# A change to a kernel

A Trainium2 kernel in raw Bass. Each change is traced through the code before it is run; then its result is given, and at the end why.

## The inputs

From the reference program:

~~~python
D_MODEL = 1024
BATCH = 1
SEQ = 512
DEPTH = 2
CTX_LEN = 256
GRID_W = 64
HEAD_DIM = 64
A_HEADS = 6
A_KV_HEADS = 2
B_HEADS = 6
B_KV_HEADS = 2
C_GROUPS = 4
C_GROUP_DIM = 64
A_Q = A_HEADS * HEAD_DIM
A_KV = A_KV_HEADS * HEAD_DIM
B_Q = B_HEADS * HEAD_DIM
B_KV = B_KV_HEADS * HEAD_DIM
C_WIDTH = C_GROUPS * C_GROUP_DIM
MIX_WIDTH = A_Q + B_Q + C_WIDTH
D_IN = A_Q + 2 * A_KV + B_Q + 2 * B_KV + C_WIDTH
WINDOW = 128
BLOCK = 128
D_FF = 2816
ROPE_THETA = 10000.0
NORM_EPS = 1e-6
N_MOD = 9
NEG_INF = -1e30
kernel_name = "hybrid_window_axial_fourier_macaron_dit"
_drawn_inputs = setup_inputs
def setup_inputs(seed: int = 0) -> dict:
    key = jax.random.key(seed)
    ks = jax.random.split(key, 24)
    f32 = jnp.float32
    nrm = lambda k, shape, s: jax.random.normal(k, shape, f32) * s
    gain = lambda k, shape: 1.0 + 0.02 * jax.random.normal(k, shape, f32)
    D, L = DEPTH, D_MODEL
    return {
        'x': nrm(ks[0], (BATCH, SEQ, D_MODEL), 1.0),
        'c': nrm(ks[1], (BATCH, D_MODEL), 1.0),
        'ctx': nrm(ks[2], (BATCH, CTX_LEN, D_MODEL), 1.0),
        'c_ctx': nrm(ks[3], (D_MODEL,), 1.0),
        'w_ada': nrm(ks[4], (D, L, N_MOD * L), 0.5 * L ** -0.5),
        'b_ada': nrm(ks[5], (D, N_MOD * L), 0.01),
        'g_ffn1': gain(ks[6], (D, L)),
        'g_mix': gain(ks[7], (D, L)),
        'g_ffn2': gain(ks[8], (D, L)),
        'w_in': nrm(ks[9], (D, L, D_IN), L ** -0.5),
        'g_qn': gain(ks[10], (D, HEAD_DIM)),
        'g_kn': gain(ks[11], (D, HEAD_DIM)),
        'sink': nrm(ks[12], (D, A_HEADS), 0.5),
        'w_four': nrm(ks[13], (D, C_GROUPS, C_GROUP_DIM, C_GROUP_DIM), C_GROUP_DIM ** -0.5),
        'w_out': nrm(ks[14], (D, MIX_WIDTH, L), MIX_WIDTH ** -0.5),
        'w1_gate': nrm(ks[15], (D, L, D_FF), L ** -0.5),
        'w1_up': nrm(ks[16], (D, L, D_FF), L ** -0.5),
        'w1_down': nrm(ks[17], (D, D_FF, L), D_FF ** -0.5),
        'w2_gate': nrm(ks[18], (D, L, D_FF), L ** -0.5),
        'w2_up': nrm(ks[19], (D, L, D_FF), L ** -0.5),
        'w2_down': nrm(ks[20], (D, D_FF, L), D_FF ** -0.5),
        'g_final': gain(ks[21], (L,)),
    }
def setup_inputs(seed=0):
    import zlib
    import numpy as np
    out = dict(_drawn_inputs(seed))
    spreads = {}
    factors = {'ctx': 2.857,
     'b_ada': 5.073,
     'g_ffn1': 8.0,
     'g_mix': 8.0,
     'g_ffn2': 8.0,
     'g_qn': 8.0,
     'g_kn': 8.0,
     'sink': 8.0,
     'g_final': 2.748}
    for name, (base, spread) in spreads.items():
        noise = np.random.default_rng([zlib.crc32(name.encode()), seed]).standard_normal(out[name].shape)
        drawn = base * np.exp(spread * noise) if base else spread * noise
        out[name] = __import__('jax').numpy.asarray(drawn.astype(out[name].dtype))
    for name, factor in factors.items():
        out[name] = (out[name] * factor).astype(out[name].dtype)
    return out
~~~

## The kernel

This version passes the check below. Parts that the changes do not touch are left out, as marked.

~~~python
from contextlib import ExitStack
import numpy as np
import concourse.bass as bass
from concourse import mybir
F32 = mybir.dt.float32
F32R = mybir.dt.float32r
BF16 = mybir.dt.bfloat16
ALU = mybir.AluOpType
ACT = mybir.ActivationFunctionType
AX = mybir.AxisListType
P = 128
D_MODEL, SEQ, CTX, DEPTH, D_FF = 1024, 512, 256, 2, 2816
GRID_W, HD, N_MOD = 64, 64, 9
NORM_EPS, NEG_INF, ROPE_THETA = 1e-6, -1e30, 10000.0
TOK = SEQ + CTX
KD = D_MODEL // P
NF = D_FF // P
GROUPS = 2
GF = NF // GROUPS
W_IN_TILES, W_OUT_TILES = 12, 8
FFN_TILES = 2 * NF + GROUPS * KD
SCALE = float(HD) ** -0.5
ADA_COLS = 384
ADA_UNITS = N_MOD * D_MODEL // ADA_COLS
UNITS_PER_STAGE = ADA_UNITS // 3
FIRST_UNITS = 6
UC = ADA_COLS // P
MODC = N_MOD * KD
KB, QB, KA, QA, VA, VB, UF = 0, (1, 2, 3), 4, (5, 6, 7), 8, 9, (10, 11)
ROPED = 8
P_RING, LAG = 4, 3
def w_in_width(layer, j):
    return TOK if layer < DEPTH - 1 or j in (VA, VB, KA, KB) else SEQ
def spans(width):
    return [(0, SEQ), (SEQ, TOK)] if width == TOK else [(0, SEQ)]
class Plan:
    def __init__(self):
# ... lines 38 to 41 left out
        for layer in range(DEPTH):
# ... lines 43 to 77 left out
def score_tiles(layer):
    blocks = 6 if layer < DEPTH - 1 else 4
    return [(b, kv, q, g) for b in range(2) for kv in range(2) for q in range(blocks) for g in range(3)]
def key_blocks(branch, q):
    if q >= 4:
        return []
    return list(range(max(0, q - 1), min(3, q + 1) + 1)) if branch == 0 else [0, 1, 2, 3]
def build(nc, x_t, ctx_t, c_cols, w_ada, b_ada, gains, g_final, qk_gain, sink, w_in, w_four, w_out,
# ... lines 86 to 89 left out
    with ctx:
        sem_of = {}
        def sem(name):
            sem_of[name] = ctx.enter_context(nc.semaphore(name))
            return sem_of[name]
        at = [nc.sbuf_base + 31 & ~31]
        def sb(name, shape, dt=F32, offset=None):
            size = int(np.prod(shape[1:])) * (2 if dt == BF16 else 4)
            if offset is None:
                offset = at[0]
                at[0] += size + 31 & ~31
            return nc.alloc_sbuf_tensor_at(name, shape, dt, offset=offset)
# ... lines 102 to 107 left out
        ones = sb("ones", [P, P])
        head_ones = sb("head_ones", [P, P])
        ident = sb("ident", [P, P])
# ... lines 111 to 125 left out
        vec_gate = sb("vec_gate", [P, 2, KD])
        row_max = sb("row_max", [P, 2])
        neg_max = sb("neg_max", [P, 4])
        row_sum = sb("row_sum", [P, 4])
        sink_exp = sb("sink_exp", [P, 4])
        row_tot = sb("row_tot", [P, 2])
        row_inv = sb("row_inv", [P, 4])
        acc = sb("acc", [P, TOK])
        rstd = sb("rstd", [P, TOK])
        work = at[0]
        room = nc.sbuf_usable_end - work
        ah = sb("ah", [P, GF, TOK], F32R, work)
        al = sb("al", [P, GF, TOK], F32R, work + 33792)
# ... lines 139 to 148 left out
        v2 = sb("v2", [P, 2, 6, 2 * P], F32R, work)
# ... lines 150 to 157 left out
        pos_lat = sb("pos_lat", [P, 2, 4, SEQ], F32, work + 55296)
        pos_ctx = sb("pos_ctx", [P, 2, 2, CTX], F32, work + 71680)
        v1 = sb("v1", [P, 6, 2, 2 * P], F32, work + 75776)
        four = sb("four", [P, 2, 2 * P], F32, work + 88064)
        wf = sb("wf", [P, 2, P], F32, work + 90112)
        k2 = sb("k2", [P, 2, 2, TOK], F32R, work + 12288)
        q2 = sb("q2", [P, 2, 3, TOK], F32R, work + 24576)
        prob = sb("prob", [P, P_RING, TOK], F32, work + 43008)
        pth = sb("pth", [P, 2, 6, 3 * P], F32R, work + 55296)
        ptl = sb("ptl", [P, 2, 6, 3 * P], F32R, work + 73728)
        corr = acc[:].rearrange("p (s n) -> p s n", s=2)
        osum = rstd[:].rearrange("p (s n) -> p s n", s=2)
        scratch = nc.dram_tensor("qk_parts", [8, 2, P, TOK], F32).ap()
        ring = [ctx.enter_context(nc.psum_tensor(f"ring{i}", [P, 1024], F32)) for i in range(2)]
        side = ctx.enter_context(nc.psum_tensor("side", [P, 1024], F32))
        bank = [ctx.enter_context(nc.psum_tensor(f"bank{i}", [P, 512], F32)) for i in range(2)]
# ... lines 174 to 183 left out
        ada_row_mm, ada_row_read, first_turned = sem("ada_row_mm"), sem("ada_row_read"), sem("first_turned")
        gate_ready = sem("gate_ready")
        silu_done, prod_done, ahi_done, alo_done = sem("silu_done"), sem("prod_done"), sem("ahi_done"), sem("alo_done")
        resid_done, sq_done, acc_done, ssq_ready = sem("resid_done"), sem("sq_done"), sem("acc_done"), sem("ssq_ready")
        std_done, rstd_ready, vec_ready = sem("std_done"), sem("rstd_ready"), sem("vec_ready")
        t1_ready, mod_done, x_ready = sem("t1_ready"), sem("mod_done"), sem("x_ready")
        tab_loaded, wf_zeroed, wf_loaded = sem("tab_loaded"), sem("wf_zeroed"), sem("wf_loaded")
        evac_done, four_mm, four_ready = sem("evac_done"), sem("four_mm"), sem("four_ready")
        v_turned, vhi_done, v_ready = sem("v_turned"), sem("vhi_done"), sem("v_ready")
        f1_done, v1_even, v1_odd = sem("f1_done"), sem("v1_even"), sem("v1_odd")
        f2_done = sem("f2_done")
        bn_done, bstd_done, brstd_done, unorm_done = sem("bn_done"), sem("bstd_done"), sem("brstd_done"), sem("unorm_done")
        sqh_done, rot_done, rope_done, qhi_done, qlo_done = sem("sqh_done"), sem("rot_done"), sem("rope_done"), sem("qhi_done"), sem("qlo_done")
        stored = [sem("stored_even"), sem("stored_odd")]
        stack_loaded = [sem("stack_loaded_even"), sem("stack_loaded_odd")]
        sc_done, max_done, nm_ready, exp_done = sem("sc_done"), sem("max_done"), sem("nm_ready"), sem("exp_done")
        tot_done, inv_ready, pn_ready = sem("tot_done"), sem("inv_ready"), sem("pn_ready")
        sink_exp_done = sem("sink_exp_done")
        p_turned, pth_done, pt_ready, pv_done = sem("p_turned"), sem("pth_done"), sem("pt_ready"), sem("pv_done")
        corr_done, osum_done, ohi_done, mix_ready = sem("corr_done"), sem("osum_done"), sem("ohi_done"), sem("mix_ready")
        fhi_done = sem("fhi_done")
        out_ready, out_stored = sem("out_ready"), sem("out_stored")
        CONSTS = 11
        def slot_free(eng, r, i=None, first=0):
            if r < 2:
                return
            name, value = plan.release[r - 2]
            if i is None:
                eng.wait_ge(sem_of[name], value)
            else:
                step = plan.release[r][1] - value
                assert plan.release[r][0] == name
                eng.wait_ge(sem_of[name], (i - first) * step + value)
        def tile_sizes(s):
            return ([KD] * (W_IN_TILES + W_OUT_TILES) if s["kind"] == "mix"
                    else ([KD] * 2 * GF + [GF] * KD) * GROUPS)
        NK = [nk for s in stages for nk in tile_sizes(s)]
        N_TILES = len(NK)
        def mix_counts(layer):
            before = sum(2 + len(score_tiles(l)) // 3 for l in range(layer))
            per = len(score_tiles(layer)) // 6
            return before + 2, before + 2 + per, before + 2 + 2 * per
        block = ctx.enter_context(nc.Block())
        @block.sync
        def _(sp):
            sp.dma_start(cond[:], c_cols).then_inc(const_loaded, 16)
            sp.dma_start(bias_ada[:], b_ada).then_inc(const_loaded, 16)
            for u in range(FIRST_UNITS):
                if u >= 4:
                    sp.wait_ge(ada_row_mm, u - 3)
                sp.dma_start(ada_first[u % 4][:], w_ada[u]).then_inc(ada_first_loaded[u % 4], 16)
                if u == 3:
                    sp.dma_start(h[:, :, 0:SEQ], x_t).then_inc(h_loaded, 16)
                    sp.dma_start(h[:, :, SEQ:TOK], ctx_t).then_inc(h_loaded, 16)
                    for dst, src in ((gain, gains), (gain_final, g_final), (qkg, qk_gain), (sinks, sink),
                                     (chan, dft_chan)):
                        sp.dma_start(dst[:], src).then_inc(more_loaded, 16)
            def load_w(t, slot, src, nk):
                if not isinstance(t, int) or t >= 2:
                    sp.wait_ge(wlo_ready, t - 1)
                sp.dma_start(raw[:, slot, 0:nk * P], src).then_inc(w_loaded[slot], 16)
            def load_ada(u):
                if not isinstance(u, int) or u > 0:
                    sp.wait_ge(ada_lat_done, u * KD)
                    sp.wait_ge(ada_prod_done, u * KD)
                sp.dma_start(ada_buf[:], w_ada[u + FIRST_UNITS]).then_inc(ada_loaded, 16)
            for s in stages:
                layer, n = s["layer"], s["n"]
                if s["kind"] == "mix":
                    load_w(s["t"], 0, w_in[layer, 0], KD)
                    load_w(s["t"] + 1, 1, w_in[layer, 1], KD)
                    sp.wait_ge(x_ready, KD * (n + 1))
                    sp.dma_start(rope_tab[:], rope).then_inc(tab_loaded, 16)
                    sp.dma_start(pos_lat[:], dft_lat).then_inc(tab_loaded, 16)
                    sp.dma_start(pos_ctx[:], dft_ctx).then_inc(tab_loaded, 16)
                    sp.wait_ge(wf_zeroed, layer + 1)
                    for g in range(4):
                        a = HD * (g % 2)
                        sp.dma_start(wf[a:a + HD, g // 2, a:a + HD], w_four[layer, g]).then_inc(wf_loaded, 16)
                    def store(q):
                        width = w_in_width(layer, q)
                        sp.wait_ge(qlo_done, 8 * layer + q + 1)
                        sp.dma_start(scratch[q, 0, :, 0:width], qkh[:, q % 2, 0:width].bitcast(F32)).then_inc(stored[q % 2], 16)
                        sp.dma_start(scratch[q, 1, :, 0:width], qkl[:, q % 2, 0:width].bitcast(F32)).then_inc(stored[q % 2], 16)
                    def load_stack(z):
# ... lines 269 to 274 left out
                        if z >= 2:
                            sp.wait_ge(sc_done, s["scores"] + len(s["tiles"]) // 4 * (z - 1))
                        rows = slice(kv * HD, kv * HD + HD)
                        for half in range(2):
                            part = slice(half * HD, half * HD + HD)
                            sp.dma_start(k2[part, slot, :, :].bitcast(F32),
                                         scratch[KA if branch == 0 else KB, :, rows, :].rearrange("x p c -> p x c")).then_inc(stack_loaded[slot], 16)
                            sp.dma_start(q2[part, slot, :, 0:width].bitcast(F32),
                                         scratch[chunks, half, rows, 0:width].rearrange("g p c -> p g c")).then_inc(stack_loaded[slot], 16)
                    for j in range(2, W_IN_TILES):
                        load_w(s["t"] + j, j % 2, w_in[layer, j], KD)
                        if 5 <= j:
                            store(j - 5)
                    load_w(s["t"] + 12, 0, w_out[layer, 0], KD)
                    store(7)
                    load_stack(0)
                    load_stack(1)
                    load_w(s["t"] + 13, 1, w_out[layer, 1], KD)
# ... lines 293 to 328 left out
        def _(pool):
# ... lines 330 to 347 left out
            def ada_ctx(u):
                for k in range(1, KD):
                    pool.wait_ge(ada_prod_done, u * KD + k + 1)
                    if k == 1:
                        if not isinstance(u, int) or u > 0:
                            pool.wait_ge(ada_turned, u)
                        pool.tensor_tensor(ada_acc[:, 1], ada_tmp[:, 0], ada_tmp[:, 1], ALU.add).then_inc(ada_ctx_done, 2)
                    else:
                        pool.wait_ge(ada_ctx_done, u * KD + k)
                        pool.tensor_tensor(ada_acc[:, 1], ada_acc[:, 1], ada_tmp[:, k % 2], ALU.add).then_inc(ada_ctx_done, 1)
            def sum_squares(n, width):
                for d in range(KD - 1):
                    pool.wait_ge(sq_done, KD * n + d + 1)
                    if d == 0:
                        if n > 0:
                            pool.wait_ge(ssq_ready, n)
                        pool.tensor_copy(acc[:, 0:width], sq[:, 0, 0:width]).then_inc(acc_done, 1)
                    else:
                        pool.wait_ge(acc_done, (KD - 1) * n + d)
                        pool.tensor_tensor(acc[:, 0:width], acc[:, 0:width], sq[:, d % 2, 0:width], ALU.add).then_inc(acc_done, 1)
            sum_squares(0, TOK)
            for s in stages:
                layer, n, ow = s["layer"], s["n"], s["out_width"]
                if s["kind"] == "mix":
                    pool.wait_ge(x_ready, KD * (n + 1))
                    pool.memset(wf[:], 0.0).then_inc(wf_zeroed, 1)
                    pool.wait_ge(tab_loaded, 48 * (layer + 1))
                    for q in range(8):
                        g, sl, width = 8 * layer + q, q % 2, w_in_width(layer, q)
                        pool.wait_ge(rot_done, g + 1)
                        if q >= 2:
                            pool.wait_ge(qlo_done, g - 1)
                        if width == TOK:
                            pool.tensor_copy(roped[:, sl, SEQ:TOK], un[:, sl, SEQ:TOK])
                        pool.tensor_tensor(rot[:, sl], rot[:, sl], rope_tab[:, 1], ALU.mult).then_inc(rope_done, 1)
                        pool.wait_ge(rope_done, 2 * g + 1)
                        pool.tensor_tensor(roped[:, sl, 0:SEQ], rot[:, sl], ucos[:, sl], ALU.add).then_inc(rope_done, 1)
                    for i, (b, kv, q, g) in enumerate(s["tiles"]):
                        si = s["scores"] + i
                        lo = SEQ - P * len(key_blocks(b, q))
                        pool.wait_ge(inv_ready, si + 1)
                        pool.tensor_scalar(prob[:, i % P_RING, lo:TOK], prob[:, i % P_RING, lo:TOK], row_inv[:, i % 4:i % 4 + 1], None,
                                           ALU.mult).then_inc(pn_ready, 1)
                    sum_squares(n + 1, ow)
                    continue
                for g in range(GROUPS):
                    u0, nu = plan.ada.get((n, g), (0, 0))
                    if nu:
                        if u0 == 0:
# ... lines 397 to 400 left out
        def act_w_in(act, s, split_hi):
# ... lines 402 to 404 left out
            def round_qk(q):
                width = w_in_width(layer, q)
                act.wait_ge(rope_done, 2 * (q0 + q) + 2)
                if q0 + q >= 2:
                    act.wait_ge(stored[q % 2], 32 * ((q0 + q) // 2))
                act.activation(qkh[:, q % 2, 0:width], roped[:, q % 2, 0:width], ACT.Copy).then_inc(qhi_done, 1)
            def head_std(j):
                width = w_in_width(layer, j)
                act.wait_ge(bn_done, 4 * layer + j - KB + 1)
                if 4 * layer + j - KB >= 1:
                    act.wait_ge(unorm_done, 4 * layer + j - KB)
                act.activation(rstd[:, 0:width], side[:, 0:width], ACT.Sqrt, bias=eps[:], scale=1.0 / HD).then_inc(bstd_done, 1)
            def round_values(b):
                for half, (a, n_) in enumerate(((0, 4), (4, 2))):
                    act.wait_ge(v_turned, 4 * layer + 2 * b + half + 1)
                    for kv, col in ((0, 0), (1, 3 * HD)):
                        last = act.activation(v2[:, b, a:a + n_, col:col + HD],
                                              bank[half][:, 0:n_ * P].rearrange("p (n f) -> p n f", f=P)[:, :, kv * HD:kv * HD + HD], ACT.Copy)
                    last.then_inc(vhi_done, 1)
# ... lines 424 to 452 left out
        def act_fourier(act, layer):
            for blk in (0, 2, 4):
                act.wait_ge(f1_done, 6 * layer + blk + 1)
                act.activation(v1[:, blk].rearrange("p c n -> p (c n)"), bank[0][:, 0:4 * P], ACT.Copy).then_inc(v1_even, 1)
            for c in range(2):
                wd = w_in_width(layer, UF[0])
                act.wait_ge(f2_done, 2 * layer + c + 1)
                act.activation(xh[:, 6 + c, 0:wd], side[:, 0:wd], ACT.Copy).then_inc(fhi_done, 1)
        @block.scalar
        def _(act):
            def split_hi(t, slot, nk):
                if isinstance(t, int):
                    act.wait_ge(w_loaded[slot], 16 * (t // 2 + 1))
                else:
                    act.wait_ge(w_loaded[slot], (t + (2 - slot)) * 8)
                if not isinstance(t, int) or t >= 2:
                    act.wait_ge(mm_done, t - 1)
                act.activation(whi[:, slot, 0:nk * P], raw[:, slot, 0:nk * P], ACT.Copy).then_inc(whi_ready, 1)
            def ada_products(u, ks):
                if ks[0] == 0:
                    act.wait_ge(ada_loaded, (u + 1) * 16)
                for k in ks:
                    if not isinstance(u, int) or u * KD + k >= 2:
                        act.wait_ge(ada_ctx_done, u * KD + (k - 1))
                    act.activation(ada_tmp[:, k % 2], ada_buf[:, k], ACT.Copy, scale=scond[:, 1, k:k + 1]).then_inc(ada_prod_done, 1)
            def square(n, d, width):
                if d >= 2:
                    act.wait_ge(acc_done, (KD - 1) * n + d - 1)
                act.activation(sq[:, d % 2, 0:width], h[:, d, 0:width], ACT.Square).then_inc(sq_done, 1)
# ... lines 482 to 514 left out
            for s in stages:
                layer, n, width, ow = s["layer"], s["n"], s["width"], s["out_width"]
                t = s["t"]
                if s["kind"] == "mix":
                    act_w_in(act, s, split_hi)
                    tiles = s["tiles"]
                    for i in range(len(tiles) + LAG + 6):
                        if i == 2:
                            act_fourier(act, layer)
                        if i < len(tiles):
# ... lines 525 to 532 left out
                            act.activation(prob[:, i % P_RING, lo:TOK], ring[(s["r"] + W_IN_TILES + i) % 2][:, lo:TOK], ACT.Exp,
                                           bias=neg_max[:, i % 4:i % 4 + 1], scale=SCALE,
                                           accum_out=row_sum[:, i % 4:i % 4 + 1]).then_inc(exp_done, 1)
                            if b == 0:
                                sc = 6 * layer + 3 * kv + g
# ... lines 538 to 540 left out
                        if 0 <= j < len(tiles):
                            b, kv, q, g = tiles[j]
                            sj, tr = s["scores"] + j, (s["scores"] + j) // 3
                            nb = len(key_blocks(b, q)) + 2
                            act.wait_ge(p_turned, sj + 1)
                            if g == 0 and j // 3 >= 2:
                                act.wait_ge(pv_done, tr - 1)
                            act.activation(pth[:, j // 3 % 2, 0:nb, g * P:(g + 1) * P],
                                           side[:, 0:nb * P].rearrange("p (n q) -> p n q", q=P), ACT.Copy).then_inc(pth_done, 1)
                        k = i - LAG - 4
                        if k >= 0 and k % 3 == 0 and k // 3 < len(tiles) // 3:
                            b, kv, q, g = tiles[k]
                            tr = s["scores"] // 3 + k // 3
                            here, there = slice(kv * HD, kv * HD + HD), slice((1 - kv) * HD, (1 - kv) * HD + HD)
                            act.wait_ge(pv_done, tr + 1)
                            act.activation(corr[here, k // 3 % 2], bank[k // 3 % 2][there, 0:3 * P], ACT.Copy).then_inc(corr_done, 1)
                        k = i - LAG - 5
                        if k >= 0 and k % 3 == 0 and k // 3 < len(tiles) // 3:
                            b, kv, q, g = tiles[k]
                            tr = s["scores"] // 3 + k // 3
                            here = slice(kv * HD, kv * HD + HD)
                            act.wait_ge(osum_done, tr + 1)
                            act.activation(xh[here, 3 * b:3 * b + 3, q * P:(q + 1) * P],
                                           osum[here, k // 3 % 2].rearrange("p (g q) -> p g q", q=P), ACT.Copy).then_inc(ohi_done, 1)
                    act.preload_act_table(ACT.Sqrt)
                    for d in range(W_OUT_TILES):
# ... lines 567 to 572 left out
                for g in range(GROUPS):
                    p0 = s["pairs"] + g * GF
                    def pair(tt, f, pi, nk_next, split=True, u=None):
                        if split:
                            split_hi(tt + 1, 1, KD)
# ... lines 578 to 620 left out
        def dve_w_in(dve, s, split_lo):
            layer, t = s["layer"], s["t"]
            e0, q0 = W_IN_TILES * layer, 8 * layer
            def head_norm_rope(j):
                sl, width = j % 2, w_in_width(layer, j)
                if j < KA:
                    b = 4 * layer + j - KB
                    dve.wait_ge(bstd_done, b + 1)
                    dve.reciprocal(rstd[:, 0:width], rstd[:, 0:width]).then_inc(brstd_done, 1)
                    dve.wait_ge(brstd_done, b + 1)
                    kq = 2 * layer + (1 if j == KB else 0)
                    dve.scalar_tensor_tensor(out=un[:, sl, 0:width], in0=un[:, sl, 0:width], scalar=qkg[:, kq:kq + 1],
                                             in1=rstd[:, 0:width], op0=ALU.mult, op1=ALU.mult).then_inc(unorm_done, 1)
                    dve.wait_ge(unorm_done, b + 1)
                dve.wait_ge(evac_done, e0 + j + 1)
                if j == 0:
                    dve.wait_ge(tab_loaded, 48 * (layer + 1))
                dve.stream_shuffle(rot[:, sl], un[:, sl, 0:SEQ], [i ^ 16 for i in range(32)])
                dve.tensor_tensor(ucos[:, sl], un[:, sl, 0:SEQ], rope_tab[:, 0], ALU.mult).then_inc(rot_done, 1)
            def rest_qk(q):
                width = w_in_width(layer, q)
                dve.wait_ge(qhi_done, q0 + q + 1)
                dve.tensor_tensor(qkl[:, q % 2, 0:width], roped[:, q % 2, 0:width], qkh[:, q % 2, 0:width].bitcast(F32),
                                  ALU.subtract).then_inc(qlo_done, 1)
            def rest_values(b):
                for half, (a, n_) in enumerate(((0, 4), (4, 2))):
                    dve.wait_ge(vhi_done, 4 * layer + 2 * b + half + 1)
                    for kv, hi, lo in ((0, 0, HD), (1, 3 * HD, 2 * HD)):
                        last = dve.tensor_tensor(
                            v2[:, b, a:a + n_, lo:lo + HD],
                            bank[half][:, 0:n_ * P].rearrange("p (n f) -> p n f", f=P)[:, :, kv * HD:kv * HD + HD],
                            v2[:, b, a:a + n_, hi:hi + HD].bitcast(F32), ALU.subtract)
                    last.then_inc(v_ready, 1)
# ... lines 654 to 663 left out
        def dve_fourier(dve, layer):
            for blk in (1, 3, 5):
                dve.wait_ge(f1_done, 6 * layer + blk + 1)
                dve.tensor_copy(v1[:, blk].rearrange("p c n -> p (c n)"), bank[1][:, 0:4 * P]).then_inc(v1_odd, 1)
            for c in range(2):
                wd = w_in_width(layer, UF[0])
                dve.wait_ge(fhi_done, 2 * layer + c + 1)
                dve.tensor_tensor(xl[:, 6 + c, 0:wd], side[:, 0:wd], xh[:, 6 + c, 0:wd].bitcast(F32), ALU.subtract).then_inc(mix_ready, 1)
        def dve_attention(dve, s):
            layer, tiles = s["layer"], s["tiles"]
            sinks_before = len(tiles) // 2 and sum(len(score_tiles(l)) // 2 for l in range(layer))
            for i in range(len(tiles) + LAG + 6):
                if i == 2:
                    dve_fourier(dve, layer)
                if i < len(tiles):
# ... lines 679 to 681 left out
                    dve.wait_ge(sc_done, si + 1)
                    dve.reduce_max(row_max[:, i % 2:i % 2 + 1], ring[(s["r"] + W_IN_TILES + i) % 2][:, lo:TOK], AX.X).then_inc(max_done, 1)
                    dve.wait_ge(max_done, si + 1)
                    m, nm = row_max[:, i % 2:i % 2 + 1], neg_max[:, i % 4:i % 4 + 1]
                    if b == 0:
                        if i == 0:
                            dve.wait_ge(sink_ready, 1)
                        sc = 6 * layer + 3 * kv + g
                        dve.tensor_scalar(nm, m, sinks8[:, sc:sc + 1], -SCALE, ALU.max, ALU.mult).then_inc(nm_ready, 1)
                    else:
                        dve.tensor_scalar(nm, m, -SCALE, None, ALU.mult).then_inc(nm_ready, 1)
                j = i - 1
                if 0 <= j < len(tiles):
                    b, kv, q, g = tiles[j]
                    sj = s["scores"] + j
                    tot = row_sum[:, j % 4:j % 4 + 1]
                    dve.wait_ge(exp_done, sj + 1)
                    if b == 0:
                        dve.wait_ge(sink_exp_done, sinks_before + j + 1)
                        dve.tensor_tensor(row_tot[:, j % 2:j % 2 + 1], tot, sink_exp[:, j % 4:j % 4 + 1], ALU.add).then_inc(tot_done, 1)
                        dve.wait_ge(tot_done, sinks_before + j + 1)
                        tot = row_tot[:, j % 2:j % 2 + 1]
                    dve.reciprocal(row_inv[:, j % 4:j % 4 + 1], tot).then_inc(inv_ready, 1)
                j = i - LAG
                if 0 <= j < len(tiles):
                    b, kv, q, g = tiles[j]
                    sj = s["scores"] + j
                    nb = len(key_blocks(b, q)) + 2
                    dve.wait_ge(pth_done, sj + 1)
                    part = slice(g * P, (g + 1) * P)
                    dve.tensor_tensor(ptl[:, j // 3 % 2, 0:nb, part], side[:, 0:nb * P].rearrange("p (n q) -> p n q", q=P),
                                      pth[:, j // 3 % 2, 0:nb, part].bitcast(F32), ALU.subtract).then_inc(pt_ready, 1)
                k = i - LAG - 4
                if k >= 0 and k % 3 == 0 and k // 3 < len(tiles) // 3:
                    b, kv, q, g = tiles[k]
                    tr = s["scores"] // 3 + k // 3
                    here = slice(kv * HD, kv * HD + HD)
                    dve.wait_ge(corr_done, tr + 1)
                    dve.tensor_tensor(osum[here, k // 3 % 2], bank[k // 3 % 2][here, 0:3 * P], corr[here, k // 3 % 2],
                                      ALU.add).then_inc(osum_done, 1)
                k = i - LAG - 5
                if k >= 0 and k % 3 == 0 and k // 3 < len(tiles) // 3:
                    b, kv, q, g = tiles[k]
                    tr = s["scores"] // 3 + k // 3
                    here, cols = slice(kv * HD, kv * HD + HD), slice(q * P, (q + 1) * P)
                    dve.wait_ge(ohi_done, tr + 1)
                    dve.tensor_tensor(xl[here, 3 * b:3 * b + 3, cols], osum[here, k // 3 % 2].rearrange("p (g q) -> p g q", q=P),
                                      xh[here, 3 * b:3 * b + 3, cols].bitcast(F32), ALU.subtract).then_inc(mix_ready, 1)
        @block.vector
        def _(dve):
            def split_lo(t, slot, nk):
                dve.wait_ge(whi_ready, t + 1)
                dve.tensor_tensor(wlo[:, slot, 0:nk * P], raw[:, slot, 0:nk * P], whi[:, slot, 0:nk * P].bitcast(F32),
                                  ALU.subtract).then_inc(wlo_ready, 1)
            def ada_lat(u, ks):
                for k in ks:
                    if k == 0:
                        dve.wait_ge(ada_loaded, (u + 1) * 16)
                        if not isinstance(u, int) or u > 0:
                            dve.wait_ge(ada_turned, u)
                        dve.tensor_scalar(ada_acc[:, 0], ada_buf[:, 0], scond[:, 0, 0:1], None, ALU.mult).then_inc(ada_lat_done, 1)
                    else:
                        dve.wait_ge(ada_lat_done, u * KD + k)
                        dve.scalar_tensor_tensor(out=ada_acc[:, 0], in0=ada_buf[:, k], scalar=scond[:, 0, k:k + 1],
                                                 in1=ada_acc[:, 0], op0=ALU.mult, op1=ALU.add).then_inc(ada_lat_done, 1)
            def ada_reduce(u):
                dve.wait_ge(ada_turned, u + 1)
                for c in range(2):
                    dve.tensor_reduce(ada_sum[:, c], bank[c][:, 0:ADA_COLS].rearrange("p (n k) -> p n k", k=P), AX.X,
                                      ALU.add).then_inc(ada_red_done, 1)
                dve.wait_ge(ada_red_done, u * 4 + 4)
                for c in range(2):
                    cols = bass.ds((u + FIRST_UNITS) * UC, UC)
                    dve.tensor_tensor(modv[:, c, cols], ada_sum[:, c], bias_ada[:, cols], ALU.add).then_inc(ada_red_done, 1)
            def gates(n, layer, stage, units, gate_scale):
                dve.wait_ge(ada_red_done, 2 + 4 * (units - FIRST_UNITS))
                if n > 0:
                    dve.wait_ge(resid_done, stages[n]["resid"])
                col = MODC * layer + 3 * KD * stage
                for c in range(2):
                    dve.tensor_scalar(vec_gate[:, c], modv[:, c, col + 2 * KD:col + 3 * KD], gate_scale, None,
                                      ALU.mult).then_inc(gate_ready, 1)
                dve.wait_ge(gate_ready, 2 * (n + 1))
# ... lines 765 to 799 left out
            def residual(t_done, d, slot, width):
                dve.wait_ge(mm_done, t_done)
                for c, (a, b) in enumerate(spans(width)):
                    last = dve.scalar_tensor_tensor(out=h[:, d, a:b], in0=ring[slot][:, a:b], scalar=vec_gate[:, c, d:d + 1],
                                                    in1=h[:, d, a:b], op0=ALU.mult, op1=ALU.add)
                last.then_inc(resid_done, 1)
# ... lines 806 to 868 left out
        def pe_mixer(pe, s, product, product_pair):
            layer, n, t, r, tiles = s["layer"], s["n"], s["t"], s["r"], s["tiles"]
# ... lines 871 to 873 left out
            def head_squares(j):
                b, width = 4 * layer + j - KB, w_in_width(layer, j)
                pe.wait_ge(evac_done, e0 + j + 1)
                if j > KB:
                    pe.wait_ge(bstd_done, b)
                for a, c in spans(width):
                    last = pe.matmul(side[:, a:c], head_ones[:], acc[:, a:c], start=True, stop=True)
                last.then_inc(bn_done, 1)
            def turn_values(b):
                pe.wait_ge(evac_done, e0 + VA + b + 1)
                for half, (a, n_) in enumerate(((0, 4), (4, 2))):
                    if b == 1:
                        pe.wait_ge(v_ready, 4 * layer + half + 1)
                    elif half == 0:
                        pe.wait_ge(four_ready, layer + 1)
                    for m in range(n_):
                        last = pe.transpose(bank[half][:, m * P:(m + 1) * P], un[:, b, (a + m) * P:(a + m + 1) * P], ident[:])
                    last.then_inc(v_turned, 1)
            def fourier():
                for blk in range(6):
# ... lines 894 to 900 left out
                    for c in range(2):
                        last = pe.matmul(bank[blk % 2][:, c * 2 * P:(c + 1) * 2 * P], uf[:, c, src * P:(src + 1) * P], four[:, c],
                                         start=True, stop=True)
                    last.then_inc(f1_done, 1)
                pe.wait_ge(v1_even, 3 * layer + 3)
                pe.wait_ge(v1_odd, 3 * layer + 3)
                pe.wait_ge(tab_loaded, 48 * (layer + 1))
                for c in range(2):
                    if c == 1:
                        pe.wait_ge(mix_ready, mix_counts(layer)[0] - 1)
                    for tab, b0, nb, (lo, hi) in ((pos_lat, 0, 4, (0, SEQ)), (pos_ctx, 4, 2, (SEQ, TOK)))[:2 if blocks == 6 else 1]:
                        for m in range(nb):
                            for part in range(2):
# ... lines 914 to 964 left out
                last.then_inc(sc_done, 1)
            def turn_probs(i):
                b, kv, q, g = tiles[i]
                si = s["scores"] + i
                nb = len(key_blocks(b, q)) + 2
                lo = TOK - nb * P
                pe.wait_ge(pn_ready, si + 1)
                if i >= 1:
                    pe.wait_ge(pt_ready, si)
                else:
                    pe.wait_ge(mix_ready, mix_counts(layer)[0])
                for m in range(nb):
                    last = pe.transpose(side[:, m * P:(m + 1) * P], prob[:, i % P_RING, lo + m * P:lo + (m + 1) * P], ident[:])
                last.then_inc(p_turned, 1)
            def weigh_values(k):
                b, kv, q, g = tiles[3 * k]
                tr = s["scores"] // 3 + k
                keys = key_blocks(b, q) + [4, 5]
                pe.wait_ge(pt_ready, s["scores"] + 3 * k + 3)
                pe.wait_ge(v_ready, 4 * (layer + 1))
                if k >= 2:
                    pe.wait_ge(osum_done, tr - 1)
                for m, kb in enumerate(keys):
                    for pt in (pth, ptl):
                        last = pe.matmul(bank[k % 2][:, 0:3 * P], v2[:, b, kb, kv * P:(kv + 1) * P], pt[:, k % 2, m, :],
                                         start=(m == 0 and pt is pth), stop=(m == len(keys) - 1 and pt is ptl))
                last.then_inc(pv_done, 1)
            for i in range(len(tiles) + LAG + 4):
                if i == 2:
                    fourier()
                if i < len(tiles):
# ... lines 996 to 1003 left out
            for d in range(W_OUT_TILES):
                slot_free(pe, r + d)
                pe.wait_ge(wlo_ready, t + d + 1)
                product(ring[(r + d) % 2], d % 2, KD, xh, xl, s["out_width"], order=[6, 7, 0, 1, 2, 3, 4, 5],
                        k_wait=(lambda k: pe.wait_ge(mix_ready, ready[k]) if k in ready else None) if d == 0 else None)
        @block.tensor
        def _(pe):
            def product(out, slot, nk, xs_hi, xs_lo, width, done=None, k_wait=None, order=None):
                order = order or list(range(nk))
                for i, k in enumerate(order):
                    if k_wait:
                        k_wait(k)
                    w_h, w_l = whi[:, slot, k * P:(k + 1) * P], wlo[:, slot, k * P:(k + 1) * P]
                    for m, (w, x) in enumerate(((w_h, xs_hi), (w_h, xs_lo), (w_l, xs_hi))):
                        for a, b in spans(width):
                            last = pe.matmul(out[:, a:b], w, x[:, k, a:b], start=(i == 0 and m == 0),
                                             stop=(i == nk - 1 and m == 2))
                last.then_inc(mm_done, 1)
# ... lines 1022 to 1034 left out
            def sum_chunks(n, width):
                pe.wait_ge(acc_done, (KD - 1) * (n + 1))
                for a, b in spans(width):
                    pe.matmul(side[:, a:b], ones[:], acc[:, a:b], start=True, stop=False)
                pe.wait_ge(sq_done, KD * (n + 1))
                for a, b in spans(width):
                    last = pe.matmul(side[:, a:b], ones[:], sq[:, (KD - 1) % 2, a:b], start=False, stop=True)
                last.then_inc(ssq_ready, 1)
            def ada_turn(u):
                pe.wait_ge(ada_lat_done, (u + 1) * KD)
                pe.wait_ge(ada_ctx_done, (u + 1) * KD)
                pe.wait_ge(ada_red_done, u * 4 + 2)
                for c in range(2):
                    for m in range(UC):
                        last = pe.transpose(bank[c][:, m * P:(m + 1) * P], ada_acc[:, c, m * P:(m + 1) * P], ident[:])
                last.then_inc(ada_turned, 1)
            pe.wait_ge(cond_ready, 1)
            pe.wait_ge(consts_ready, CONSTS)
            def turn_first(u):
                pe.wait_ge(ada_row_read, u + 1)
                for m in range(UC):
                    o = 2 * (UC * u + m)
                    last = pe.transpose(ring[1][:, o:o + 2], ada_rows[:, u % 2, m * P:(m + 1) * P], ident[0:2, 0:2])
                last.then_inc(first_turned, 1)
# ... lines 1059 to 1077 left out
                def one(tt, slot):
                    pe.wait_ge(wlo_ready, tt + 1)
                    product(ring[slot], slot, KD, xh, xl, width)
# ... lines 1081 to 1107 left out
                    def down(tt, slot):
                        pe.wait_ge(wlo_ready, tt + 1)
                        product(ring[slot], slot, GF, ah, al, width,
                                k_wait=lambda k: pe.wait_ge(alo_done, a0 + max(k + 1, GF - 2)) if k == 0 or k >= GF - 2 else None)
# ... lines 1112 to 1121 left out
def columns_of_w_in():
    a_q, a_k, a_v, b_q, b_k, b_v, u = 0, 384, 512, 640, 1024, 1152, 1280
    head = lambda base, i: list(range(base + i * HD, base + (i + 1) * HD))
    run = lambda base: list(range(base, base + P))
    pairs = lambda base: [head(base, g) + head(base, g + 3) for g in range(3)]
    tiles = [run(b_k)] + pairs(b_q) + [run(a_k)] + pairs(a_q) + [run(a_v), run(b_v), run(u), run(u + P)]
    return [i for tile in tiles for i in tile]
def rows_of_w_out():
    head = lambda base, i: list(range(base + i * HD, base + (i + 1) * HD))
    rows = [i for base in (0, 384) for g in range(3) for i in head(base, g) + head(base, g + 3)]
    return rows + list(range(768, 1024))
# ... lines 1133 to 1141 left out
    def dft(n):
        k = np.outer(np.arange(n), np.arange(n)) % n
        return np.cos(2 * np.pi * k / n) / np.sqrt(n), np.sin(2 * np.pi * k / n) / np.sqrt(n)
# ... lines 1145 to 1149 left out
    def positions(n):
        cos, sin = dft(n)
        return np.stack([cos, -sin]).reshape(2, n // P, P, n).transpose(2, 0, 1, 3)
    f = lambda a: np.ascontiguousarray(a, dtype=np.float32)
    return f(rope), f(chan), f(positions(SEQ)), f(positions(CTX))
def kernel(**inputs):
# ... lines 1156 to 1164 left out
    arrays = {
# ... lines 1166 to 1172 left out
        "qk_gain": c(np.tile(np.stack([a["g_qn"], a["g_kn"]], 1).reshape(DEPTH * 2, HD), (1, 2)).T),
        "sink": c(np.broadcast_to(a["sink"].reshape(1, -1), (P, DEPTH * 6))),
        "w_in": tiles(a["w_in"][:, :, columns_of_w_in()], W_IN_TILES),
# ... lines 1176 to 1182 left out
    args = {k: nc.dram_tensor(k, v.shape, mybir.dt.from_np(v.dtype), kind="ExternalInput").ap() for k, v in arrays.items()}
    out = nc.dram_tensor("out", (P, KD, SEQ), F32, kind="ExternalOutput").ap()
# ... lines 1185 to 1188 left out
~~~

## The check

Each version is built for the chip and then run in the instruction-level simulator with its race detector on. The run must end, and the outputs must be finite and agree with the reference within bounds. A version can fail by a data race, a semaphore race, a deadlock, NaN or inf, wrong values, a read of memory that it has not written, or a refusal by the build. The simulator fills memory that was never written with NaN and refuses most reads of bytes that still belong to an earlier tile.

## Change 1, to the kernel above

~~~diff
--- before.py
+++ after.py
@@ -28,7 +28,7 @@
 MODC = N_MOD * KD
 KB, QB, KA, QA, VA, VB, UF = 0, (1, 2, 3), 4, (5, 6, 7), 8, 9, (10, 11)
 ROPED = 8
-P_RING, LAG = 4, 3
+P_RING, LAG = 3, 2
 def w_in_width(layer, j):
     return TOK if layer < DEPTH - 1 or j in (VA, VB, KA, KB) else SEQ
 def spans(width):
@@ -129,7 +129,7 @@
         row_sum = sb("row_sum", [P, 4])
         sink_exp = sb("sink_exp", [P, 4])
         row_tot = sb("row_tot", [P, 2])
-        row_inv = sb("row_inv", [P, 4])
+        row_inv = sb("row_inv", [P, 8])
         acc = sb("acc", [P, TOK])
         rstd = sb("rstd", [P, TOK])
         work = at[0]
@@ -163,6 +163,7 @@
         k2 = sb("k2", [P, 2, 2, TOK], F32R, work + 12288)
         q2 = sb("q2", [P, 2, 3, TOK], F32R, work + 24576)
         prob = sb("prob", [P, P_RING, TOK], F32, work + 43008)
+        diag = sb("diag", [P, 2, 3, P], F32, work + 52224)
         pth = sb("pth", [P, 2, 6, 3 * P], F32R, work + 55296)
         ptl = sb("ptl", [P, 2, 6, 3 * P], F32R, work + 73728)
         corr = acc[:].rearrange("p (s n) -> p s n", s=2)
@@ -187,6 +188,7 @@
         resid_done, sq_done, acc_done, ssq_ready = sem("resid_done"), sem("sq_done"), sem("acc_done"), sem("ssq_ready")
         std_done, rstd_ready, vec_ready = sem("std_done"), sem("rstd_ready"), sem("vec_ready")
         t1_ready, mod_done, x_ready = sem("t1_ready"), sem("mod_done"), sem("x_ready")
+        pos_loaded = sem("pos_loaded")
         tab_loaded, wf_zeroed, wf_loaded = sem("tab_loaded"), sem("wf_zeroed"), sem("wf_loaded")
         evac_done, four_mm, four_ready = sem("evac_done"), sem("four_mm"), sem("four_ready")
         v_turned, vhi_done, v_ready = sem("v_turned"), sem("vhi_done"), sem("v_ready")
@@ -197,9 +199,10 @@
         stored = [sem("stored_even"), sem("stored_odd")]
         stack_loaded = [sem("stack_loaded_even"), sem("stack_loaded_odd")]
         sc_done, max_done, nm_ready, exp_done = sem("sc_done"), sem("max_done"), sem("nm_ready"), sem("exp_done")
-        tot_done, inv_ready, pn_ready = sem("tot_done"), sem("inv_ready"), sem("pn_ready")
+        tot_done, inv_ready, diag_done = sem("tot_done"), sem("inv_ready"), sem("diag_done")
         sink_exp_done = sem("sink_exp_done")
         p_turned, pth_done, pt_ready, pv_done = sem("p_turned"), sem("pth_done"), sem("pt_ready"), sem("pv_done")
+        oadd_done = sem("oadd_done")
         corr_done, osum_done, ohi_done, mix_ready = sem("corr_done"), sem("osum_done"), sem("ohi_done"), sem("mix_ready")
         fhi_done = sem("fhi_done")
         out_ready, out_stored = sem("out_ready"), sem("out_stored")
@@ -232,7 +235,7 @@
                 if u >= 4:
                     sp.wait_ge(ada_row_mm, u - 3)
                 sp.dma_start(ada_first[u % 4][:], w_ada[u]).then_inc(ada_first_loaded[u % 4], 16)
-                if u == 3:
+                if u == 0:
                     sp.dma_start(h[:, :, 0:SEQ], x_t).then_inc(h_loaded, 16)
                     sp.dma_start(h[:, :, SEQ:TOK], ctx_t).then_inc(h_loaded, 16)
                     for dst, src in ((gain, gains), (gain_final, g_final), (qkg, qk_gain), (sinks, sink),
@@ -252,10 +255,10 @@
                 if s["kind"] == "mix":
                     load_w(s["t"], 0, w_in[layer, 0], KD)
                     load_w(s["t"] + 1, 1, w_in[layer, 1], KD)
+                    load_w(s["t"] + 2, 0, w_in[layer, 2], KD)
+                    load_w(s["t"] + 3, 1, w_in[layer, 3], KD)
                     sp.wait_ge(x_ready, KD * (n + 1))
                     sp.dma_start(rope_tab[:], rope).then_inc(tab_loaded, 16)
-                    sp.dma_start(pos_lat[:], dft_lat).then_inc(tab_loaded, 16)
-                    sp.dma_start(pos_ctx[:], dft_ctx).then_inc(tab_loaded, 16)
                     sp.wait_ge(wf_zeroed, layer + 1)
                     for g in range(4):
                         a = HD * (g % 2)
@@ -281,8 +284,11 @@
                                          scratch[KA if branch == 0 else KB, :, rows, :].rearrange("x p c -> p x c")).then_inc(stack_loaded[slot], 16)
                             sp.dma_start(q2[part, slot, :, 0:width].bitcast(F32),
                                          scratch[chunks, half, rows, 0:width].rearrange("g p c -> p g c")).then_inc(stack_loaded[slot], 16)
-                    for j in range(2, W_IN_TILES):
+                    for j in range(4, W_IN_TILES):
                         load_w(s["t"] + j, j % 2, w_in[layer, j], KD)
+                        if j == 6:
+                            sp.dma_start(pos_lat[:], dft_lat).then_inc(pos_loaded, 16)
+                            sp.dma_start(pos_ctx[:], dft_ctx).then_inc(pos_loaded, 16)
                         if 5 <= j:
                             store(j - 5)
                     load_w(s["t"] + 12, 0, w_out[layer, 0], KD)
@@ -371,7 +377,7 @@
                 if s["kind"] == "mix":
                     pool.wait_ge(x_ready, KD * (n + 1))
                     pool.memset(wf[:], 0.0).then_inc(wf_zeroed, 1)
-                    pool.wait_ge(tab_loaded, 48 * (layer + 1))
+                    pool.wait_ge(tab_loaded, 16 * (layer + 1))
                     for q in range(8):
                         g, sl, width = 8 * layer + q, q % 2, w_in_width(layer, q)
                         pool.wait_ge(rot_done, g + 1)
@@ -384,10 +390,13 @@
                         pool.tensor_tensor(roped[:, sl, 0:SEQ], rot[:, sl], ucos[:, sl], ALU.add).then_inc(rope_done, 1)
                     for i, (b, kv, q, g) in enumerate(s["tiles"]):
                         si = s["scores"] + i
-                        lo = SEQ - P * len(key_blocks(b, q))
+                        if i == 0:
+                            pool.wait_ge(f1_done, 6 * (layer + 1))
+                        if g == 0 and i >= 6:
+                            pool.wait_ge(pv_done, si // 3 - 1)
                         pool.wait_ge(inv_ready, si + 1)
-                        pool.tensor_scalar(prob[:, i % P_RING, lo:TOK], prob[:, i % P_RING, lo:TOK], row_inv[:, i % 4:i % 4 + 1], None,
-                                           ALU.mult).then_inc(pn_ready, 1)
+                        pool.tensor_scalar(diag[:, i // 3 % 2, g], ident[:], row_inv[:, i % 8:i % 8 + 1], None,
+                                           ALU.mult).then_inc(diag_done, 1)
                     sum_squares(n + 1, ow)
                     continue
                 for g in range(GROUPS):
@@ -634,7 +643,7 @@
                     dve.wait_ge(unorm_done, b + 1)
                 dve.wait_ge(evac_done, e0 + j + 1)
                 if j == 0:
-                    dve.wait_ge(tab_loaded, 48 * (layer + 1))
+                    dve.wait_ge(tab_loaded, 16 * (layer + 1))
                 dve.stream_shuffle(rot[:, sl], un[:, sl, 0:SEQ], [i ^ 16 for i in range(32)])
                 dve.tensor_tensor(ucos[:, sl], un[:, sl, 0:SEQ], rope_tab[:, 0], ALU.mult).then_inc(rot_done, 1)
             def rest_qk(q):
@@ -701,7 +710,9 @@
                         dve.tensor_tensor(row_tot[:, j % 2:j % 2 + 1], tot, sink_exp[:, j % 4:j % 4 + 1], ALU.add).then_inc(tot_done, 1)
                         dve.wait_ge(tot_done, sinks_before + j + 1)
                         tot = row_tot[:, j % 2:j % 2 + 1]
-                    dve.reciprocal(row_inv[:, j % 4:j % 4 + 1], tot).then_inc(inv_ready, 1)
+                    if j >= 8:
+                        dve.wait_ge(diag_done, sj - 7)
+                    dve.reciprocal(row_inv[:, j % 8:j % 8 + 1], tot).then_inc(inv_ready, 1)
                 j = i - LAG
                 if 0 <= j < len(tiles):
                     b, kv, q, g = tiles[j]
@@ -717,8 +728,11 @@
                     tr = s["scores"] // 3 + k // 3
                     here = slice(kv * HD, kv * HD + HD)
                     dve.wait_ge(corr_done, tr + 1)
-                    dve.tensor_tensor(osum[here, k // 3 % 2], bank[k // 3 % 2][here, 0:3 * P], corr[here, k // 3 % 2],
-                                      ALU.add).then_inc(osum_done, 1)
+                    o, at_g0 = osum[:, k // 3 % 2], bank[k // 3 % 2]
+                    dve.tensor_tensor(o[here], at_g0[here, 0:3 * P], corr[here, k // 3 % 2], ALU.add).then_inc(oadd_done, 1)
+                    dve.wait_ge(oadd_done, tr + 1)
+                    dve.tensor_tensor(o[here, 0:P], o[here, 0:P], at_g0[here, 3 * P:4 * P], ALU.mult)
+                    dve.tensor_tensor(o[here, P:3 * P], o[here, P:3 * P], side[here, TOK:TOK + 2 * P], ALU.mult).then_inc(osum_done, 1)
                 k = i - LAG - 5
                 if k >= 0 and k % 3 == 0 and k // 3 < len(tiles) // 3:
                     b, kv, q, g = tiles[k]
@@ -904,7 +918,7 @@
                     last.then_inc(f1_done, 1)
                 pe.wait_ge(v1_even, 3 * layer + 3)
                 pe.wait_ge(v1_odd, 3 * layer + 3)
-                pe.wait_ge(tab_loaded, 48 * (layer + 1))
+                pe.wait_ge(pos_loaded, 32 * (layer + 1))
                 for c in range(2):
                     if c == 1:
                         pe.wait_ge(mix_ready, mix_counts(layer)[0] - 1)
@@ -968,7 +982,7 @@
                 si = s["scores"] + i
                 nb = len(key_blocks(b, q)) + 2
                 lo = TOK - nb * P
-                pe.wait_ge(pn_ready, si + 1)
+                pe.wait_ge(exp_done, si + 1)
                 if i >= 1:
                     pe.wait_ge(pt_ready, si)
                 else:
@@ -984,6 +998,11 @@
                 pe.wait_ge(v_ready, 4 * (layer + 1))
                 if k >= 2:
                     pe.wait_ge(osum_done, tr - 1)
+                pe.wait_ge(diag_done, s["scores"] + 3 * k + 3)
+                if k >= 1:
+                    pe.wait_ge(osum_done, tr)
+                for g, o in enumerate((bank[k % 2][:, 3 * P:4 * P], side[:, TOK:TOK + P], side[:, TOK + P:TOK + 2 * P])):
+                    pe.matmul(o, ones[:], diag[:, k % 2, g], start=True, stop=True)
                 for m, kb in enumerate(keys):
                     for pt in (pth, ptl):
                         last = pe.matmul(bank[k % 2][:, 0:3 * P], v2[:, b, kb, kv * P:(kv + 1) * P], pt[:, k % 2, m, :],
~~~

### Trace

1. Hunks in order.
- `P_RING, LAG = 3, 2`: `prob` has 3 slots, and the turn, split and output stages move one trip earlier.
- `row_inv` grows to 8 columns.
- New `diag` [P,2,3,P] at `work + 52224`.
- New semaphores `pos_loaded`, `diag_done` (in place of `pn_ready`) and `oadd_done`.
- The `h` and constant loads are issued at `u == 0`.
- `w_in` tiles 2 and 3 load before the `x_ready` wait, and the `pos_*` loads leave `tab_loaded`.
- The loop starts at `j = 4`; `pos_lat` and `pos_ctx` load at `j == 6`.
- Pool and DVE wait `tab_loaded` at `16 * (layer + 1)`.
- Pool writes `diag = ident * row_inv` instead of scaling `prob`.
- The DVE reciprocal uses `j % 8` and gains a `diag_done` wait.
- DVE multiplies `osum` by `bank[..][3P:4P]` and `side[768:1024]`.
- PE waits on `pos_loaded`; `turn_probs` waits on `exp_done`.
- `weigh_values` gains three matmuls into `bank` and `side`.

2. Left out: `__init__`, `act_w_in`, the PE attention loop (996 to 1003), the ACT waits before `Exp` (525 to 532), the `slot_free` uses in `scores`, and the offsets of `un`, `uf`, `roped` and `rope_tab`. No finding below rests on them.

3. Space. `prob` is now 3·768·4 = 9216 bytes, from 43008 to 52224. `diag` is 2·3·128·4 = 3072 bytes, from 52224 to 55296, where `pth` starts. Both fit in the old fourth `prob` slot. `row_inv` takes 32 bytes, the same rounded size as before. Pool's first `diag` write waits on `f1_done >= 6*(layer+1)`, so the Fourier matmuls that read `uf` are complete.

4. Loads.
- `load_w(t+2)` waits `wlo_ready >= t+1`, and `load_w(t+3)` waits for `t+2`. Can these deadlock ahead of `x_ready`? `split_hi(t+1)` needs `mm_done >= t`, which the previous stage supplies. `split_hi` for `t+2` is not needed by either wait. The split order on ACT and DVE is unprinted.
- `tab_loaded` now has one DMA per layer, so 16 and 32 match the waits. `pos_loaded` has two per layer, so 32 and 64 match.
- Layer 1 is issued only after `x_ready`, so its increments cannot meet the layer 0 waits.
- `store(j - 5)` still runs for j = 5 to 11, giving stores 0 to 6, followed by `store(7)`.
- The `pos_*` loads come later than before, after the same `x_ready` wait, and `fourier` waits on them before its reads.

5. `row_inv` ring. At j = 8, DVE waits `diag_done >= sj - 7 = scores + 1`, which is Pool's read of column 0 for tile 0. At j = 71 the wait is `scores + 64`, tile 63, column 7. That overwrite is closed. Pool reads only after `inv_ready >= si + 1`.

6. `diag` ring. At i = 6, g = 0, Pool waits `pv_done >= tr(2) - 1`, so group 0 is done. `pv_done` is attached to the last matmul of `weigh_values`. The Trainium skill, "TensorE: Matmul & The Clock Gate", states that matmuls start and end in program order, so the three `diag` reads of group 0 are finished by then. PE reads after `diag_done >= scores + 3k + 3`. The scores offsets are 0 and 72, both multiples of 3.

7. Accumulation flags. The matmul into `bank[k%2][:, 384:512]` has `start=True` and clears the bank's bits. The value group then starts again on columns 0:384 and clears bits only, so the data in 384:512 stays. The values are right: `ones.T @ diag` puts `row_inv[q]` in column q on every partition, and that matches the `(g q)` layout of `osum`. Columns 768:896 take g = 1 and 896:1024 take g = 2, matching `o[here, P:3P]`.

8. The new matmuls into `side` against ACT and DVE. `side` is 1024 fp32, two banks, with columns 512:1024 in the second. `weigh_values(k)` has waited `pt_ready >= scores + 3k + 3`. If a later `turn_probs(3k+3)` was issued before it, ACT's copy `side[:, 0:nb*P]` for that tile is ordered only by `p_turned`. Whether that happens depends on the unprinted PE loop, so it is a possibility and not yet a finding.

9. The new DVE read of `side`. Does `side[here, TOK:TOK + 2 * P]` overlap in time with PE transposes into the same bank?
- The read happens at trip i = 3k + LAG + 4 = 3k + 6, which is i = 6 for group 0.
- In the same trip DVE first runs `j = i - LAG = 4`: the `ptl` subtraction for tile 4, which raises `pt_ready` to `scores + 5`.
- `turn_probs(5)` waits only on `exp_done >= si + 1` and `pt_ready >= si = scores + 5`. Both can hold before DVE starts the `osum` block.
- Tiles in layer 0 are ordered b, kv, q, g, so tile 5 is (0,0,1,2). `key_blocks(0,1)` is [0,1,2], which gives nb = 5.
- The transposes write `side[:, 0:640]`, and m = 4 writes columns 512:640 in the second bank on all 128 partitions.
- DVE meanwhile waits `corr_done`, adds, waits `oadd_done`, and then reads columns 768:1024 of that bank on partitions 0 to 63.

10. Is there a wait that orders the pair?
- PE waits on `osum_done` only inside `weigh_values`. `weigh_values(1)` waits `osum_done >= tr`, but it first needs `pt_ready >= scores + 6`, which is tile 5's split. `turn_probs(5)` must therefore be issued before `weigh_values(1)`, whatever the unprinted loop says, and that wait cannot guard it.
- In the other direction, DVE's read follows `corr_done >= 1`. ACT raises it at its trip i = 6 (`k = i - LAG - 4 = 0`), after `pv_done >= 1` and after `p_turned` for its tile j. If ACT's j is `i - LAG`, that is tile 4, and turn 5 is not covered.
- `pv_done` would cover it only if PE issued `weigh_values(0)` after `turn_probs(5)`. The same question returns for each group whose tile 3k+5 has nb of 5 or more, because `turn_probs(3k+5)` is released by DVE just before the read.
- ACT's copy of `side[:, 0:640]` for tile 5 follows `p_turned`.

11. If PE does issue `weigh_values(0)` after turn 5, the pair of step 8 to look at is at tile 5: its matmuls write `side[:, 768:1024]`, ACT copies tile 5's columns 512:640, and PE has waited only for `pt_ready >= scores + 3`. The order with `weigh_values(0)` before turn 5 leaves an unordered pair in the second bank. The Trainium skill, "PSUM — Partial Sum Buffer", states that two engines on one bank and quadrant collide even at disjoint columns, reads against reads included, and that guards must go by bank.

12. The remaining places.
- The two DVE multiplies write disjoint columns of `o`, both after the `oadd_done` wait, and each takes one PSUM input.
- `osum_done` is attached to the second multiply only, and ACT reads `o[here, 0:P]` written by the first.
- Reuse of the `prob` ring is guarded in unprinted lines.

13. Weighing. Space, counts and values hold, and no printed line shows a build refusal or a deadlock. The first fault is expected at group 0 of layer 0's attention: the second bank of `side` is accessed by two engines with no ordering. The forecast is a PSUM bank conflict reported as a data race. The chance of a pass rests on the detector comparing bytes and not banks, since the columns are disjoint.

Verdict before the run: it fails with a data race (chance of passing: 22 in 100).

### Result

The version failed with a data race.

~~~text
PsumBankConflict: PSUM bank conflict (core 0): Activation READ(side) and the earlier PE WRITE(side) both use PSUM bank 5, partitions 0-31, and nothing orders them: the earlier instruction is PE instruction #4039 and engine Activation is only synchronized with PE instructions through #4036.
Prior Instruction I-9773 :  PE Matmult out=[dt.float32@side_set+896:[[1024, 128], [1, 128]]] in=[dt.float32@diag_113_set+256:[[768, 128], [1, 128]], dt.float32@ones_55_set:[[128, 128], [1, 128]]] start_tensor_calc=True stop_tensor_calc=True tile_size=(128, 128) tile_position=(0, 0) 
Current Instruction I-2330 : ACT Activation wait:S[p_turned]>=4 out=[dt.float32r@pth_114_set+2304:[[4608, 128], [384, 5], [1, 128]]] in=[dt.float32@side_set:[[1024, 128], [1, 640]], 0, 1, 0] func=ActivationFunctionType.Copy  update:S[pth_done]++1
~~~

## Trying a fix

Step 8 found it, in step 11's second order: PE #4039 is group 0's third `ones`/`diag` matmul, into `side` at 896. It follows turn 3, whose `p_turned>=4` releases Activation's 640-column copy, synchronized only through #4036. Both use PSUM bank 5.

~~~diff
--- before.py
+++ after.py
@@ -733,5 +733,5 @@
                     dve.wait_ge(oadd_done, tr + 1)
                     dve.tensor_tensor(o[here, 0:P], o[here, 0:P], at_g0[here, 3 * P:4 * P], ALU.mult)
-                    dve.tensor_tensor(o[here, P:3 * P], o[here, P:3 * P], side[here, TOK:TOK + 2 * P], ALU.mult).then_inc(osum_done, 1)
+                    dve.tensor_tensor(o[here, P:3 * P], o[here, P:3 * P], bank[(k // 3 + 1) % 2][here, 0:2 * P], ALU.mult).then_inc(osum_done, 1)
                 k = i - LAG - 5
                 if k >= 0 and k % 3 == 0 and k // 3 < len(tiles) // 3:
@@ -1002,5 +1002,5 @@
                 if k >= 1:
                     pe.wait_ge(osum_done, tr)
-                for g, o in enumerate((bank[k % 2][:, 3 * P:4 * P], side[:, TOK:TOK + P], side[:, TOK + P:TOK + 2 * P])):
+                for g, o in enumerate((bank[k % 2][:, 3 * P:4 * P], bank[(k + 1) % 2][:, 0:P], bank[(k + 1) % 2][:, P:2 * P])):
                     pe.matmul(o, ones[:], diag[:, k % 2, g], start=True, stop=True)
                 for m, kb in enumerate(keys):
~~~

Both new uses of `side` go. At `weigh_values(k)` the other `bank` is free: `osum_done >= tr` covers group k-1, and for k = 0 `v1_even` and `v1_odd` cover the Fourier copies. The next group waits for `osum_done` before overwriting the factors. Counts and space stay as they were. The risk left is a fault hidden later, such as `prob` reuse or the second layer, whose guards rest partly on left-out lines; a pass is likely. Chance of passing: 83 in 100.

The patched version passed the check.

The run confirms that the new `side` accesses were the fault and that the patch cures it under the check; it was not run on a chip. Nothing of the change is given up: the `osum_done >= tr` wait already stood there. The try's "in step 11's second order" is false: that order has `weigh_values(0)` after turn 5, but the message puts it right after turn 3, so before turn 5. The DVE read had to move with the factors that it reads, so the write and the read were not tested apart.

## Why change 1 failed

The Trainium skill, "PSUM — Partial Sum Buffer", decides it: two engines on one bank and quadrant collide whatever the addresses. On a chip an overlap raises `PSUM_COLLISION` and the reader mostly gets wrong data.

The same wide copy stands in the original kernel. There `weigh_values` wrote only `bank`, so `p_turned` and `pt_ready` ordered the transposes into `side` against ACT and DVE.

The trace in hindsight. Step 8 named the reported pair but left it open on the unprinted PE loop, without computing tile 3's 640 columns. Step 11 supplied the bank rule but placed the pair at tile 5.

Step 8's "ordered only by `p_turned`" leaves out, for k ≥ 1, a wait that does not order the pair: that copy also waits `pv_done`, which covers groups up to k − 1 only. Step 10 guessed ACT's j. Step 2's "No finding below rests on them" goes too far: which tile's copy meets the new matmuls depends on the unprinted PE loop. Step 3's "Both fit in the old fourth `prob` slot" is false: `diag` alone fills that slot, and `prob` keeps the first three. Step 11's "PE has waited only for `pt_ready >= scores + 3`" is false in the order that it assumes: `turn_probs(5)` would already have waited for `scores + 5`.

The DVE read against `turn_probs(5)` (steps 9 and 10) is likely a second fault, not run alone; the patched version lacks that read. It keeps step 12's split multiply, and the check accepted it. Step 13's doubt is settled: the detector compares banks.

To carry over. When a change adds an access to unused columns of an existing PSUM tensor, map those columns to their 2 KiB bank and list every other engine's access to that bank at its widest shape. Each such pair that shares a 32-partition quadrant needs an order, by one wait or a chain of them, even where the columns are disjoint.
